# A change to a kernel

A Trainium2 kernel in Tile. Each change is traced through the code before it is run; then its result is given, and at the end why.

## The reference

~~~python
import numpy as np
def setup_inputs():
    batch, channels, d, h, w = (8, 32, 32, 32, 32)
    kernel_size = 2
    return {'x': np.random.randn(batch, channels, d, h, w).astype(np.float32), 'kernel_size': kernel_size}
def reference(x: np.ndarray, kernel_size: int) -> np.ndarray:
    batch, channels, d, h, w = x.shape
    out_d = d // kernel_size
    out_h = h // kernel_size
    out_w = w // kernel_size
    result = np.zeros((batch, channels, out_d, out_h, out_w), dtype=np.float32)
    for i in range(out_d):
        for j in range(out_h):
            for k in range(out_w):
                d_s = i * kernel_size
                h_s = j * kernel_size
                w_s = k * kernel_size
                window = x[:, :, d_s:d_s + kernel_size, h_s:h_s + kernel_size, w_s:w_s + kernel_size].copy()
                result[:, :, i, j, k] = np.mean(window, axis=(-3, -2, -1))
    return result
import numpy as _np_drawn
_drawn = setup_inputs
def setup_inputs():
    _np_drawn.random.seed(59819582)
    return _drawn()
~~~

## The kernel

This version passes the check below.

~~~python
from contextlib import ExitStack
import concourse.bass as bass
import concourse.tile as tile
from concourse import bass_utils, mybir
from concourse._compat import with_exitstack
F32 = mybir.dt.float32
KF = 256
@with_exitstack
def pool_rows(
    ctx: ExitStack,
    tc: tile.TileContext,
    x: bass.AP,
    kernel_size: int,
    out: bass.AP,
):
    nc = tc.nc
    assert kernel_size == 2, "only kernel_size == 2 supported"
    B, C, D, H, W = x.shape
    P = nc.NUM_PARTITIONS
    assert (B * C, D, H, W) == (2 * P, 32, 32, 32)
    add = mybir.AluOpType.add
    xf = x.rearrange("b c d h w -> (b c d h w)")
    of = out.rearrange("b c d h w -> (b c d h w)")
    regions = []
    done = 0
    for pairs in (31, 1):
        n = P * pairs
        regions.append((
            xf[done * 8 * KF:(done + n) * 8 * KF].rearrange("(p f) -> p f", p=P),
            of[done * KF:(done + n) * KF].rearrange("(p f) -> p f", p=P)))
        done += n
    assert done == B * C * D // 2
    pool = ctx.enter_context(tc.tile_pool(name="ring", bufs=1))
    ring = pool.tile([P, 160 * KF], F32, name="ring")
    obuf = pool.tile([P, 32 * KF], F32, name="obuf")
    dummy = pool.tile([P, 1], F32, name="dummy")
    plan = [
        (0, 0, 64, 0),
        (0, 64, 32, 64),
        (0, 96, 32, 96),
        (0, 128, 32, 128),
        (0, 160, 32, 0),
        (0, 192, 32, 32),
        (0, 224, 24, 64),
        (1, 0, 8, 88),
    ]
    stores = [
        (0, 0, 24),
        (0, 24, 7),
        (1, 0, 1),
    ]
    column = [sum((31, 1)[:r]) for r in range(2)]
    def pool_unit(buf, o0, kb):
        od = kb // 8
        a = buf.rearrange("p (o dd e) -> p o dd e", o=od, dd=2)
        b = buf[:, :od * 1024]
        first = nc.vector.tensor_add(
            out=b.rearrange("p (o e) -> p o e", o=od), in0=a[:, :, 0], in1=a[:, :, 1])
        tc.keep_in_program_order(first)
        bv = b.rearrange("p (e ww) -> p e ww", ww=2)
        c = buf[:, od * 1024:od * 1536]
        nc.vector.tensor_add(out=c, in0=bv[:, :, 0], in1=bv[:, :, 1])
        cv = c.rearrange("p (j hh k) -> p j hh k", hh=2, k=16)
        nc.vector.tensor_tensor_reduce(
            out=obuf[:, o0 * KF:(o0 + od) * KF].rearrange("p (j k) -> p j k", k=16),
            in0=cv[:, :, 0], in1=cv[:, :, 1],
            scale=0.125, scalar=0.0, op0=add, op1=add, accum_out=dummy[:, :],
        )
    for r, k0, kb, r0 in plan:
        nc.sync.dma_start(
            out=ring[:, r0 * KF:(r0 + kb) * KF],
            in_=regions[r][0][:, k0 * KF:(k0 + kb) * KF])
        for o in range(0, kb, 32):
            n = min(kb - o, 32)
            pool_unit(ring[:, (r0 + o) * KF:(r0 + o + n) * KF],
                      column[r] + (k0 + o) // 8, n)
    for r, k0, kb in stores:
        c = column[r] + k0
        nc.sync.dma_start(
            out=regions[r][1][:, k0 * KF:(k0 + kb) * KF],
            in_=obuf[:, c * KF:(c + kb) * KF],
        )
def kernel_body(tc: tile.TileContext, x: bass.AP, kernel_size: int, out: bass.AP):
    nc = tc.nc
    pool_rows(tc, x, kernel_size, out)
    tc.close()
    tc.compile()
    blocks = nc.main_func.blocks
    opening, program = blocks[0].instructions, blocks[tc.starting_block_idx].instructions
    load = next(i for i in program if isinstance(i, mybir.InstDMACopy))
    assert load.engine == nc.sync.engine
    barrier = next(
        n for n, i in enumerate(opening)
        if i.engine == load.engine and isinstance(i, mybir.InstDrain))
    program.remove(load)
    opening.insert(barrier, load)
    closing = blocks[-1].instructions
    stores = [
        i for i in program
        if isinstance(i, mybir.InstDMACopy) and "out_" in i.outs[0].memref]
    kept = [u.id for i in stores for u in i.sync_info.on_update]
    final = next(
        i for i in closing
        if i.engine == nc.sync.engine and isinstance(i, mybir.InstDrain))
    waits = {w.id: w for w in final.sync_info.on_wait}
    closing[closing.index(final)] = mybir.InstDrain(
        name=final.name, engine=final.engine, ins=[], outs=[], is_reset_sema=False,
        sync_info=mybir.SyncInfo(
            on_wait=[w for n, w in waits.items() if n not in kept], on_update=[]))
    reset = next(
        n for n, i in enumerate(closing)
        if isinstance(i, mybir.InstDrain) and i.is_reset_sema)
    first, stop = closing[reset].reset_range_start, closing[reset].reset_range_stop
    assert isinstance(closing[reset + 1], mybir.InstISA)
    while len(closing) > reset:
        closing.pop()
    n = first
    while n < stop:
        m = n
        while m < stop and m not in kept:
            m += 1
        if m > n:
            closing.append(mybir.InstDrain(
                name=nc.get_next_instruction_name(), engine=nc.gpsimd.engine, ins=[], outs=[],
                is_reset_sema=True, reset_range_start=n, reset_range_stop=m))
            nc.gpsimd.sem_clear(range(n, m))
        n = m + 1
    for n in kept:
        w = waits[n]
        closing.append(mybir.InstEventSemaphore(
            name=nc.get_next_instruction_name(), engine=nc.sync.engine, ins=[], outs=[],
            sync_info=mybir.SyncInfo(
                on_wait=[w],
                on_update=[mybir.SyncUpdate(
                    sync_type="semaphore", id=n, ant_name=w.ant_name,
                    update_mode="sem-sub-imm", update_value=w.wait_value)])))
_INS = ['x', 'kernel_size']
_OUTS = [((8, 32, 16, 16, 16), 'float32')]
_NUMBERS = {'kernel_size': 2}
def kernel(**inputs):
    import numpy as _np
    import concourse.bacc as _bacc
    import concourse.tile as _tile
    from concourse import mybir as _mybir
    from concourse.bass_utils import run_bass_kernel_spmd as _run
    nc = _bacc.Bacc("TRN2", target_bir_lowering=False, num_devices=1)
    arrays, args = {}, []
    for name in _INS:
        if name in _NUMBERS:
            args.append(_NUMBERS[name])
            continue
        a = _np.ascontiguousarray(inputs[name])
        if a.dtype.kind in "iu":
            a = a.astype(_np.int64)
        arrays[f"in_{name}_dram"] = a
        args.append(nc.dram_tensor(f"in_{name}_dram", a.shape, _mybir.dt.from_np(a.dtype), kind="ExternalInput").ap())
    for i, (shape, dtype) in enumerate(_OUTS):
        dt = _mybir.dt.from_np(_np.dtype(dtype))
        args.append(nc.dram_tensor(f"out_{i}_dram", shape, dt, kind="ExternalOutput").ap())
    with _tile.TileContext(nc) as tc:
        kernel_body(tc, *args)
    r = _run(nc, [arrays], core_ids=[0])
    got = tuple(r.results[0][f"out_{i}_dram"] for i in range(len(_OUTS)))
    return got[0]
~~~

## The check

Each version is built for the chip and then run in the instruction-level simulator with its race detector on. The run must end, and the outputs must be finite and agree with the reference within bounds. A version can fail by a data race, a semaphore race, a deadlock, NaN or inf, wrong values, a read of memory that it has not written, or a refusal by the build. The simulator fills memory that was never written with NaN and refuses most reads of bytes that still belong to an earlier tile. Tile gives a tile its slot at its first write; tiles of one tag take their slots in the order in which the code first writes them, while other ready work may be reordered; a deadlock over slots is found when the kernel is built.

## Change 1, to the kernel above

~~~diff
--- before.py
+++ after.py
@@ -23,7 +23,7 @@
     of = out.rearrange("b c d h w -> (b c d h w)")
     regions = []
     done = 0
-    for pairs in (31, 1):
+    for pairs in (16, 16):
         n = P * pairs
         regions.append((
             xf[done * 8 * KF:(done + n) * 8 * KF].rearrange("(p f) -> p f", p=P),
@@ -35,21 +35,25 @@
     obuf = pool.tile([P, 32 * KF], F32, name="obuf")
     dummy = pool.tile([P, 1], F32, name="dummy")
     plan = [
-        (0, 0, 64, 0),
+        (0, 0, 32, 0),
+        (0, 32, 32, 32),
         (0, 64, 32, 64),
         (0, 96, 32, 96),
-        (0, 128, 32, 128),
-        (0, 160, 32, 0),
-        (0, 192, 32, 32),
-        (0, 224, 24, 64),
-        (1, 0, 8, 88),
+        (1, 0, 32, 128),
+        (1, 32, 32, 0),
+        (1, 64, 16, 32),
+        (1, 80, 16, 48),
+        (1, 96, 16, 64),
+        (1, 112, 8, 80),
+        (1, 120, 8, 88),
     ]
     stores = [
-        (0, 0, 24),
-        (0, 24, 7),
-        (1, 0, 1),
+        (nc.scalar, 0, 0, 16),
+        (nc.sync, 1, 0, 12),
+        (nc.sync, 1, 12, 3),
+        (nc.sync, 1, 15, 1),
     ]
-    column = [sum((31, 1)[:r]) for r in range(2)]
+    column = [sum((16, 16)[:r]) for r in range(2)]
     def pool_unit(buf, o0, kb):
         od = kb // 8
         a = buf.rearrange("p (o dd e) -> p o dd e", o=od, dd=2)
@@ -74,9 +78,9 @@
             n = min(kb - o, 32)
             pool_unit(ring[:, (r0 + o) * KF:(r0 + o + n) * KF],
                       column[r] + (k0 + o) // 8, n)
-    for r, k0, kb in stores:
+    for queue, r, k0, kb in stores:
         c = column[r] + k0
-        nc.sync.dma_start(
+        queue.dma_start(
             out=regions[r][1][:, k0 * KF:(k0 + kb) * KF],
             in_=obuf[:, c * KF:(c + kb) * KF],
         )
@@ -99,6 +103,7 @@
         i for i in program
         if isinstance(i, mybir.InstDMACopy) and "out_" in i.outs[0].memref]
     kept = [u.id for i in stores for u in i.sync_info.on_update]
+    kept = [n for j, n in enumerate(kept) if n not in kept[j + 1:]]
     final = next(
         i for i in closing
         if i.engine == nc.sync.engine and isinstance(i, mybir.InstDrain))
~~~

### Trace

1. Hunks in order.
 - `for pairs in (16, 16)`: region split of `xf` and `of`.
 - `plan`: eleven loads instead of eight, touching `ring` offsets, `k0`, and the unit sizes given to `pool_unit`.
 - `stores`: four stores, the first on `nc.scalar`, reading `obuf`.
 - `column`: offset of region 1 in `obuf`.
 - Store loop: `queue.dma_start`.
 - `kept`: duplicate semaphore ids dropped, last occurrence kept. No PSUM and no tile shape is touched.

2. Regions. With `pairs`=16, n = 128*16 = 2048. Region 0 of `xf` is [0, 2048*8*256), which is 32768 elements per partition, or 128 KF. Region 1 has the same size and follows it. `of` gives 16 KF per partition in each region. `done` ends at 4096, and B*C*D//2 = 256*32/2 = 4096, so the assertion holds. One group of 8 KF is 2048 floats, two 32x32 planes. A depth pair starts at an even plane, and 2048 groups is whole, so no window crosses a region or partition edge. Closed.

3. Do the loads cover both regions? Region 0: 0, 32, 64, 96, each 32 long, end 128. Region 1: 0+32, 32+32, 64+16, 80+16, 96+16, 112+8, 120+8, end 128. Ring ranges: [0,32), [32,64), [64,96), [96,128), [128,160), [0,32), [32,48), [48,64), [64,80), [80,88), [88,96). The largest end is 160, equal to the tile. Every load is at most 32 long, so the inner loop runs once and its unit covers exactly what was loaded.

4. `obuf` columns, with `column` = [0, 16]. Region 0 units write 0-4, 4-8, 8-12, 12-16. Region 1 units write 16-20, 20-24, 24-26 (k0=64, od=2), 26-28, 28-30, 30-31 (k0=112), 31-32 (k0=120). Stores read 0-16, 16-28, 28-31, 31-32. Each range is fully written, and the four destinations are [0,16) of region 0 and [0,12), [12,15), [15,16) of region 1. All output is written once.

5. The new unit size kb=16. od=2, `a` is 2x2x1024 = 4096 = 16*256. `b` is the first 2048 floats, `c` is [2048,3072), inside 4096. `cv` has 1024/(2*16) = 32 rows j, and the output view has 512/16 = 32. For kb=8: `c` is [1024,1536), j = 16 on both sides. Does the in-place first add overwrite unread input? It writes o*1024+e and reads o*2048+e and o*2048+1024+e, so the write is never ahead of the reads. For o=1, e=0 it writes 1024, whose value was read at o=0, e=0. fp32 `tensor_tensor` runs at 1x by the Trainium skill's page on VectorE perf modes, so the split half-way order of the two-port modes does not arise. Values hold.

6. Ring reuse. Load 5 writes [0,32) after unit 0; loads 6 and 7 write halves of unit 1's [32,64); loads 8, 9, 10 write parts of unit 2's [64,96). Unit 2 has `b` at 64-80 and `c` at 80-88. Thus load 10 (88-96) overlaps only the first add's input, load 8 overlaps add 1 and add 2, and load 9 overlaps all three instructions. These overlaps are plain slices of one tile and Tile's access history orders them. Could load 10 be put ahead of 8 on the queue? It could become ready sooner, but the ranges are disjoint, so no bytes conflict. Nor does a load wait on a store, and every unit needs only its own load. No wait cycle forms.

7. Semaphores: can a shared DMA semaphore be reached by the wrong increment? There are 15 DMAs and eight HW DMA processors. The assignment itself is not printed. If it goes round in issue order, DMA k shares with k-8. The Trainium skill's DMA page warns that two in-flight DMAs on one semaphore can satisfy a wait with mixed increments. The second users are loads 8, 9, 10, each starting only after the first add of unit 2. VectorE, in order, had by then waited for loads 0, 1, 2. Swapping 8, 9, 10 among themselves changes nothing. The stores come twelfth to fifteenth, sharing with loads 3, 4, 5, 6. Store A reads columns 12-16, which follow unit 3 and its wait on load 3. Store B needs unit 7, after units 4-6. Store C needs unit 9 and store D unit 10. Each earlier load was already consumed. Under this assignment no wait sees mixed increments.

8. The scalar store. The Trainium skill allows HWDGE DMAs from ACT, with both operands here SBUF and DRAM, fp32 to fp32. It reads `obuf[:, 0:16*KF]`, written by VectorE, and being on another engine it needs a VectorE wait, which Tile generates. Later VectorE writes go to columns 16 and up, disjoint. Completion is not FIFO across queues, but no store's correctness depends on another's: each has separate source and destination bytes.

9. The moved load. `load = next(...)` takes the first DMA in `program`. Could that be the scalar store? It depends on four units and so on load 0, hence must follow. The first load has an unused ring and no predecessor; its engine is sync, so the assertion holds. It now fills [0,32) only, and load 1 fills [32,64) with its own wait for unit 1.

10. The closing edits. `kept` takes the updates of all four stores, the scalar one included, because selection is by "out_" in the memref. The final sync drain drops their waits; `waits` still holds them if the drain named them. Is the scalar store's semaphore in that drain? No instruction reads the outputs afterwards, and a tail drain that covers outstanding work likely names it. That line is not printed.

11. The dedupe. If two stores shared an id, the old list would wait for the value twice after a subtraction had zeroed it. With distinct ids, as in step 7, the new line changes nothing; with equal ids, one wait at the final value and one subtraction leaves zero. The clear loop skips every kept id, in any order, since it tests membership; with adjacent kept ids `m > n` is false and n advances. So GpSimd never clears a semaphore still being raised. VectorE's waits on the loads sharing these ids are finished before its own part of the end, so the later subtraction takes nothing from them. For the scalar store, sync waits for its full count before subtracting.

12. Weighing. Coverage, shapes, overlaps and legality close with numbers. The riskiest new access is the scalar store with its completion waited by the sync `InstEventSemaphore`; `kept = [u.id for i in stores ...]` together with `on_wait=[w]` closes it. What remains open is the unprinted semaphore assignment and the drain's wait list. The forecast is that the version passes.

Verdict before the run: it passes the check (chance of passing: 86 in 100).

### Result

The version passed the check. It also gave the right result on a Trainium2 chip.

## Why change 1 passed

A near version deadlocked:

~~~text
DeadlockException: Deadlock detected!
simulate(): machine quiescent with 1 timeline(s) still parked — deadlock:
  Core 0: SP is stuck at I-149 (EventSemaphore): DMAHW5_49 (Sem106) is 0 and must be >= 32. Everything found on this core that adds to it has run; SP I-107 (DMACopy, kernel.py:83) is the last in program order.
~~~

From that version to this one:

~~~diff
--- before.py
+++ after.py
@@ -104,4 +104,5 @@
         if isinstance(i, mybir.InstDMACopy) and "out_" in i.outs[0].memref]
     kept = [u.id for i in stores for u in i.sync_info.on_update]
+    kept = [n for j, n in enumerate(kept) if n not in kept[j + 1:]]
     final = next(
         i for i in closing
~~~

The weak place is the closing code, which emits one `InstEventSemaphore` for each entry of `kept`. Each entry waits for the semaphore's final value and then subtracts that same `w.wait_value`.

`kept` is gathered from the updates of all stores, so two stores on one semaphore enter its id twice. The first entry would take the value to zero. The second would wait for the old total, which nothing can raise again.

The near version, which lacks only the dedupe line, shows this: SP is stuck at I-149 on DMAHW5_49 (Sem106), which "is 0 and must be >= 32", with every adder finished. A wait of 32 is two DMA increments of 16, and since removing duplicates from `kept`, which holds only store ids, cures the hang, the pair is two stores. The message names the last adder, SP I-107 at kernel.py:83, which by the diff's line numbers is the stores' `queue.dma_start`; it does not name the other.

`kept = [n for j, n in enumerate(kept) if n not in kept[j + 1:]]` leaves one wait and one subtraction per id. Waiting for the whole total is also sound with both DMAs in flight: the Trainium skill's DMA page says only the full count means landed, and 32 needs all of both. The deciding rule, one wait-and-subtract per semaphore, comes from the code, and the message confirms it. Ring overlaps, coverage and `obuf` columns close by count. The separate chip run also gave the right result.

The trace in hindsight. The forecast was right. Step 11 decided it: "If two stores shared an id, the old list would wait for the value twice after a subtraction had zeroed it".

Step 7's "sharing with loads 3, 4, 5, 6" is false as a full account: the near run shows a repeated id in `kept`, so at least two stores shared one semaphore. The assignment was a guess from unprinted lines. Step 11's "with distinct ids, as in step 7, the new line changes nothing" rests on it, though its equal-ids branch holds. Step 12 then names `kept = [u.id for i in stores ...]` as the closing line, while the dedupe line is the one that prevents the hang.

The pass settles for this build that the final drain held every kept id, since `waits[n]` was found. Step 10 had left that open.

To carry over. When a kernel's closing code waits on and subtracts from semaphores gathered per DMA, check that each id is handled once, because several stores can share one semaphore after the plan or the store queues change.
